# A change to a kernel

A Trainium2 kernel in raw Bass. Each change is traced through the code before it is run; then its result is given, and at the end why.

## The inputs

From the reference program:

~~~python
D_MODEL = 1024
BATCH = 1
SEQ = 1024
DEPTH = 1
CHUNK = 64
HEAD_DIM = 64
SB_HEADS = D_MODEL // 4 // HEAD_DIM
SB_WIDTH = SB_HEADS * HEAD_DIM
SB_BLOCK = 128
LRU_WIDTH = D_MODEL // 2
LRU_BLOCKS = 8
LRU_BLOCK_DIM = LRU_WIDTH // LRU_BLOCKS
LRU_C = 8.0
CONV_WIDTH = 4
SWA_HEADS = D_MODEL // 4 // HEAD_DIM
SWA_KV_HEADS = 2
SWA_GROUP = SWA_HEADS // SWA_KV_HEADS
SWA_WIDTH = SWA_HEADS * HEAD_DIM
SWA_KV_WIDTH = SWA_KV_HEADS * HEAD_DIM
WINDOW = 128
WINDOW_CHUNKS = WINDOW // CHUNK
REL_BUCKETS = 32
REL_MAX_DIST = 128
D_MIX = SB_WIDTH + LRU_WIDTH + SWA_WIDTH
D_IN = 3 * SB_WIDTH + 2 * LRU_WIDTH + SWA_WIDTH + 2 * SWA_KV_WIDTH
D_FF = 4 * D_MODEL
EPS = 1e-6
NEG_INF = -1e30
kernel_name = "hymba_style_sb_rglru_swa_encoder"
_drawn_inputs = setup_inputs
def setup_inputs(seed: int = 0) -> dict:
    key = jax.random.key(seed)
    ks = jax.random.split(key, 20)
    f32 = jnp.float32
    L = DEPTH
    def nrm(k, shape, scale):
        return jax.random.normal(k, shape, f32) * scale
    def gain(k, shape):
        return 1.0 + 0.05 * jax.random.normal(k, shape, f32)
    a0 = jax.random.uniform(ks[10], (L, LRU_WIDTH), f32, 0.9, 0.999)
    return {
        "x": jax.random.normal(ks[0], (BATCH, SEQ, D_MODEL), f32),
        "g_pre_mix": gain(ks[1], (L, D_MODEL)),
        "w_in": nrm(ks[2], (L, D_MODEL, D_IN), D_MODEL ** -0.5),
        "conv_w": nrm(ks[3], (L, CONV_WIDTH, LRU_WIDTH), CONV_WIDTH ** -0.5),
        "conv_b": nrm(ks[4], (L, LRU_WIDTH), 0.01),
        "lru_wa": nrm(ks[5], (L, LRU_BLOCKS, LRU_BLOCK_DIM, LRU_BLOCK_DIM), LRU_BLOCK_DIM ** -0.5),
        "lru_ba": nrm(ks[6], (L, LRU_WIDTH), 0.01),
        "lru_wx": nrm(ks[7], (L, LRU_BLOCKS, LRU_BLOCK_DIM, LRU_BLOCK_DIM), LRU_BLOCK_DIM ** -0.5),
        "lru_bx": nrm(ks[8], (L, LRU_WIDTH), 0.01),
        "lru_lambda": jnp.log(a0) - jnp.log1p(-a0),
        "swa_sinks": nrm(ks[9], (L, SWA_HEADS), 0.5),
        "rel_bias": nrm(ks[11], (REL_BUCKETS, SWA_HEADS), 0.5),
        "g_group": gain(ks[12], (L, D_MIX)),
        "w_out": nrm(ks[13], (L, D_MIX, D_MODEL), D_MIX ** -0.5),
        "g_post_mix": gain(ks[14], (L, D_MODEL)),
        "g_pre_mlp": gain(ks[15], (L, D_MODEL)),
        "w_ff_in": nrm(ks[16], (L, D_MODEL, D_FF), D_MODEL ** -0.5),
        "w_ff_out": nrm(ks[17], (L, D_FF, D_MODEL), D_FF ** -0.5),
        "g_post_mlp": gain(ks[18], (L, D_MODEL)),
    }
def setup_inputs(seed=0):
    import zlib
    import numpy as np
    out = dict(_drawn_inputs(seed))
    spreads = {}
    factors = {'lru_ba': 41.591, 'lru_bx': 29.392, 'swa_sinks': 200.0}
    for name, (base, spread) in spreads.items():
        noise = np.random.default_rng([zlib.crc32(name.encode()), seed]).standard_normal(out[name].shape)
        drawn = base * np.exp(spread * noise) if base else spread * noise
        out[name] = __import__('jax').numpy.asarray(drawn.astype(out[name].dtype))
    for name, factor in factors.items():
        out[name] = (out[name] * factor).astype(out[name].dtype)
    return out
~~~

## The kernel

This version passes the check below. Parts that the changes do not touch are left out, as marked.

~~~python
import math
from contextlib import ExitStack
import numpy as np
import concourse.bass as bass
from concourse import mybir
F32 = mybir.dt.float32
F32R = mybir.dt.float32r
U32 = mybir.dt.uint32
ALU = mybir.AluOpType
ACT = mybir.ActivationFunctionType
AX_X = mybir.AxisListType.X
P = 128
BANK = 512
S = 1024
D = 1024
HEAD = 64
CHUNK = 64
DFF = 4 * D
LRU_TILES = 4
EPS = 1e-6
NEG_INF = -1e30
SIGN = 0x80000000
LRU_C = 8.0
CONV_WIDTH = 4
SCALE = 1.0 / math.sqrt(HEAD)
GELU_C = 2.0 * math.sqrt(2.0 / math.pi)
TOK = S // P
KD = D // P
HALVES = S // BANK
GRANULE = 256
IN_COLS = [768, 1024, 1280, 1536, 0, 256, 512, 1792, 2048]
N_IN = len(IN_COLS)
OUT_K = 4
N_OUT = 4
FF_STEP = 512
N_STEPS = DFF // FF_STEP
G0 = N_IN + N_OUT
REL_BUCKETS = 32
REL_SPAN = 3 * CHUNK - 1
def bucket_onehot():
    starts = [0, 1, 2, 3, 4, 5, 6, 7, 8, 12, 16, 23, 32, 46, 64, 91]
    table = np.zeros((REL_BUCKETS, REL_SPAN + 1), np.float32)
    for m in range(REL_SPAN):
        rel = m - (2 * CHUNK - 1)
        bucket = sum(abs(rel) >= s for s in starts) - 1
        table[bucket + (REL_BUCKETS // 2 if rel > 0 else 0), m] = 1.0
    return table
def encoder_layer(nc, x, g_pre_mix, w_in, conv_w, conv_b, lru_wa, lru_ba, lru_wx, lru_bx,
                  lru_lambda, swa_sinks, rel_bias, g_group, w_out, g_post_mix, g_pre_mlp,
                  w_ff_in, w_ff_out, g_post_mlp, onehot, out):
    h_dram = nc.dram_tensor("h_spill", [S, D], F32, kind="Internal").ap()
    rel_dram = nc.dram_tensor("rel_row", [4, REL_SPAN + 1], F32, kind="Internal").ap()
    with ExitStack() as ctx:
        K = 1024
        base = (nc.sbuf_base + 31) // 32 * 32
        ACT_AT, W_AT, STAGE_AT, Y_AT, X_AT, WORK_AT, CONST_AT = (
            base, base + 64 * K, base + 96 * K, base + 104 * K, base + 136 * K,
            base + 176 * K, base + 200 * K)
        cursor = [CONST_AT]
        def at(name, shape, offset, dt=F32):
            return nc.alloc_sbuf_tensor_at(name, shape, dt, offset=offset)
        def const(name, width):
            t = at(name, [P, width], cursor[0])
            cursor[0] += (4 * width + 31) // 32 * 32
            return t
        def sem(name):
            return ctx.enter_context(nc.semaphore(name))
        act_hi = at("act_hi", [P, KD, S], ACT_AT, F32R)
        act_lo = at("act_lo", [P, KD, S], ACT_AT + 32 * K, F32R)
        vtok = at("vtok", [P, TOK, 256], ACT_AT)
        cvtok = at("cvtok", [P, TOK, P], ACT_AT + 8 * K)
# ... lines 72 to 91 left out
        xr = at("xr", [P, 10, S], X_AT)
        f_hi = at("f_hi", [P, OUT_K, S], X_AT, F32R)
        f_lo = at("f_lo", [P, OUT_K, S], X_AT + 16 * K, F32R)
        relu = at("relu", [P, 2, S], X_AT + 32 * K)
        work = at("work", [P, 6, S], WORK_AT)
# ... lines 97 to 130 left out
        ps = ctx.enter_context(nc.psum_tensor("ps", [P, 8, BANK], F32))
# ... lines 132 to 167 left out
        grp_sq, grp_sum, grp_var, grp_rs0, mix_hi, mix_lo = (
            sem("grp_sq"), sem("grp_sum"), sem("grp_var"), sem("grp_rs0"),
            sem("mix_hi"), sem("mix_lo"))
        y_ready, y_added = sem("y_ready"), sem("y_added")
        xb_loaded = [sem(f"xb_loaded{i}") for i in range(2)]
        rows_loaded, y_scaled, h_ready, h_stored = (
# ... lines 174 to 176 left out
        h_loaded, out_scaled, out_ready, out_stored = (
            sem("h_loaded"), sem("out_scaled"), sem("out_ready"), sem("out_stored"))
        act_step, dve_step, pool_step = sem("act_step"), sem("dve_step"), sem("pool_step")
        f_squared = sem("f_squared")
        block = ctx.enter_context(nc.Block())
        def proj_tile(g, n):
            if g < 4:
                return xr[:, 2 * g + n, :]
            if g < 8:
                return y[:, 2 * (g - 4) + n, :]
            return xr[:, 8 + n, :]
        sq_t = [y[:, 0, :], y[:, 1, :]]
        sk_t = [y[:, 2, :], y[:, 3, :]]
        sv_t = [y[:, 4, :], y[:, 5, :]]
        cq_t = [y[:, 6, :], y[:, 7, :]]
        ck_t, cv_t = xr[:, 8, :], xr[:, 9, :]
        o_t = [work[:, 0, :], work[:, 1, :], *[xr[:, 4 + c, :] for c in range(LRU_TILES)],
               work[:, 2, :], work[:, 3, :]]
        def w_slot(t, slot, kind):
            v = t[:, slot, :]
            return (v.rearrange("p (k n) -> p k n", k=KD) if kind == "in"
                    else v.rearrange("p (k n) -> p k n", k=OUT_K))
        GROUPS = ((2, 3, 4, 5), (6, 7), (0, 1))
        Y0 = 6 * TOK
        N_EARLY = 9
        def bank_out(n):
            return 5 if n < N_EARLY else 4 + n % 4
        def early(s):
            return max(0, N_EARLY * (s - 2) // (len(SB) - 2))
        def banks_out(n):
            return TOK * (n if n <= 2 else 2 * n - 2)
        def tile_copied(g, n):
            return 4 * g + 3 + n
        def slot_free(eng, g, q=None, m=None):
            if q is None:
                if 2 <= g < N_IN + 2:
                    eng.wait_ge(proj_ready, 4 * (g - 1))
                elif g >= N_IN + 2:
                    eng.wait_ge(y_ready, banks_out(g - 1 - N_IN))
            elif m == 1:
                eng.wait_ge(y_ready, Y0 + 16 * q)
            elif m < 4:
                eng.wait_ge(hid_ready, 8 * q + 4 * (m - 1))
            else:
                eng.wait_ge(y_ready, Y0 + 16 * q + 8)
        SB = [(p, half, j, max(0, P * j - BANK * half))
              for p in range(2) for half in range(HALVES)
              for j in reversed(range(4 * (half + 1)))]
        def first_of_chain(s):
            return s == 0 or SB[s][:2] != SB[s - 1][:2]
        def last_of_chain(s):
            return s == len(SB) - 1 or SB[s][:2] != SB[s + 1][:2]
        def chain_of(s):
            return 2 * SB[s][0] + SB[s][1]
        def diagonal(s):
            return SB[s][2] * P >= SB[s][1] * BANK
        def masked(eng, s, raw, on_diagonal):
            if diagonal(s):
                eng.wait_ge(on_diagonal, sum(diagonal(r) for r in range(s + 1)))
            else:
                eng.wait_ge(raw, s + 1)
        def carries(s):
            return sum(not last_of_chain(r) for r in range(s + 1))
        def adds(s):
            return sum(not first_of_chain(r) for r in range(s + 1))
        SPLIT_STEP = next((s for s in range(len(SB)) if early(s) >= TOK), len(SB))
        @block.sync
        def _(sp):
            def half_granule(dst, src, piece, slot):
                if not (isinstance(piece, int) and piece < 2):
                    sp.wait_ge(w_lo_ready, piece - 1)
                sp.dma_start(dst, src).then_inc(stage_loaded[slot], 16)
            def load_in(g, w, col):
                for s in range(2):
                    half_granule(stage[:, s, :].rearrange("p (k n) -> p k n", k=4),
                                 w[BANK * s:BANK * (s + 1), bass.ds(col, GRANULE)]
                                 .rearrange("(k p) n -> p k n", p=P), 2 * g + s, s)
            def load_out(g, w, rows, col):
                for s in range(2):
                    half_granule(stage[:, s, :].rearrange("p (k n) -> p k n", k=2),
                                 w[bass.ds(rows[s], 2 * P), col:col + BANK]
                                 .rearrange("(k p) n -> p k n", p=P), 2 * g + s, s)
            for half in range(2):
                for i in range(4 * half, 4 * half + 4):
                    sp.dma_start(y[:, i, :], x[0, P * i:P * (i + 1), :])\
                        .then_inc(x_loaded[half], 16)
                load_in(half, w_in[0], IN_COLS[half])
            for g in range(2, N_IN):
                load_in(g, w_in[0], IN_COLS[g])
                if g == 2:
# ... lines 267 to 271 left out
            for n in range(2):
                load_out(N_IN + n, w_out[0], (2 * P, 4 * P), 512 * n)
            load_out(N_IN + 2, w_out[0], (6 * P, 0), 0)
            load_out(N_IN + 3, w_out[0], (6 * P, 0), 512)
            sp.wait_ge(expo_ready, len(SB))
            for i in range(4):
                sp.dma_start(x_again[:, i, :], x[0, P * i:P * (i + 1), :])\
# ... lines 279 to 311 left out
        N_CONST_LOADS = 10
        @block.gpsimd
        def _(pool):
            n = [0]
            def after(ins):
                n[0] += 1
                ins.then_inc(pool_step, 1)
                pool.wait_ge(pool_step, n[0])
# ... lines 320 to 341 left out
            def sum_squares(grp, tiles):
                pool.wait_ge(grp_sq, sum(len(x) for x in GROUPS[:grp + 1]))
                while len(tiles) > 1:
                    for a, b in zip(tiles[0::2], tiles[1::2]):
                        ins = nc.gpsimd.tensor_tensor(a, a, b, ALU.add)
                        if len(tiles) > 2:
                            after(ins)
                    tiles = tiles[0::2]
                ins.then_inc(sq_summed, 1)
# ... lines 351 to 356 left out
            def keep_before(t):
                return nc.gpsimd.affine_select(out=t, in_=t, compare_op=ALU.is_gt, fill=0.0,
                                               base=0, pattern=[[0, 2], [1, P]],
                                               channel_multiplier=-1)
            def weights_mask(s):
                if diagonal(s):
                    b, c0 = s % 2, SB[s][3]
                    pool.wait_ge(w_raw, s + 1)
                    keep_before(sb_w[:, b, :, c0:c0 + P]).then_inc(w_masked, 1)
# ... lines 366 to 387 left out
        def _(pe):
            def three_passes(dst, stat, mov, first, last):
                nc.tensor.matmul(dst, stat[0], mov[0], start=first, stop=False)
                nc.tensor.matmul(dst, stat[0], mov[1], start=False, stop=False)
                return nc.tensor.matmul(dst, stat[1], mov[0], start=False, stop=last)
            def turn_inputs(first, half):
                for k in range(KD):
# ... lines 395 to 403 left out
                    for i in range(4):
                        mm = nc.tensor.transpose(ps[:, 4 + t % 4, P * i:P * (i + 1)],
                                                 y[:, 4 * half + i, P * k:P * (k + 1)], ident[:, :])
                    mm.then_inc(xt_ready, 1)
            def feature_major(slot, n, half, last_inc, first=None, g=None):
                whi, wlo = w_slot(w_hi, slot, "in"), w_slot(w_lo, slot, "in")
                for k in range(KD):
# ... lines 411 to 416 left out
                    mm = three_passes(ps[:, 2 * n + half, :],
                                      (whi[:, k, cols], wlo[:, k, cols]),
                                      (act_hi[:, k, toks], act_lo[:, k, toks]),
                                      k == 0, k == KD - 1)
                mm.then_inc(last_inc, 1)
            def first_granule(first, g, inc):
                turn_inputs(first, 0)
# ... lines 424 to 426 left out
                feature_major(g % 2, 0, 1, inc, first, g)
                pe.wait_ge(rstd_ready, 1 if first == 0 else 6)
                if first == 0:
                    pe.wait_ge(tables_ready, 1)
                for i in range(TOK):
                    mm = nc.tensor.matmul(ps[:, 6 + i // 4, P * (i % 4):P * (i % 4 + 1)],
                                          rstd[:, i:i + 1].to_broadcast([P, P]), ident[:, :],
                                          start=True, stop=True)
                mm.then_inc(rs_spread, 1)
                feature_major(g % 2, 1, 1, inc)
            def token_major(slot, a_hi, a_lo, s, ks, bank, first=0, last=OUT_K - 1):
                whi, wlo = w_slot(w_hi, slot, "out"), w_slot(w_lo, slot, "out")
                for k in ks:
                    toks = slice(P * s, P * (s + 1))
                    mm = three_passes(ps[:, bank, :],
                                      (a_hi[:, k, toks], a_lo[:, k, toks]),
                                      (whi[:, k, :], wlo[:, k, :]), k == first, k == last)
                return mm
            pe.wait_ge(flip_ready, 1)
            def gates(c):
                pe.wait_ge(conv_ready, c + 1)
                if c == 0:
                    pe.wait_ge(gate_w_loaded, 16 * 16)
                    pe.wait_ge(band_copied, 1)
                else:
                    pe.wait_ge(gate_sig, 2 * c)
                for m in range(2):
                    for half in range(HALVES):
                        mm = nc.tensor.matmul(ps[:, 4 + 2 * m + half, :], gate_w[:, m, c, :],
                                              work[:, 0, BANK * half:BANK * (half + 1)],
                                              start=True, stop=True)
                mm.then_inc(gates_ready, 1)
            first_granule(0, 0, proj_ready)
            pe.wait_ge(consts_loaded, 16 * N_CONST_LOADS)
            nc.tensor.matmul(ps[0:4, 4, 0:REL_SPAN + 1], rel_c[0:REL_BUCKETS, :], onehot_c,
                             start=True, stop=True).then_inc(rel_summed, 1)
            for g in range(1, N_IN):
                pe.wait_ge(w_lo_ready, 2 * (g + 1))
                for half in range(HALVES):
# ... lines 466 to 475 left out
            def group_sums(grp, bank, squares):
                pe.wait_ge(sq_summed, grp + 1)
                for i in range(TOK):
                    mm = nc.tensor.matmul(ps[:, bank, i:i + 1], squares[:, P * i:P * (i + 1)],
                                          ones[:, :], start=i == 0, stop=True,
                                          skip_group_check=True)
                mm.then_inc(grp_sum, 1)
            def turn_v():
                for i in range(TOK):
                    for a in range(2):
                        mm = nc.tensor.transpose(ps[:, 4 + i // 2, 256 * (i % 2) + P * a:
                                                    256 * (i % 2) + P * (a + 1)],
                                                 sv_t[a][:, P * i:P * (i + 1)], ident[:, :])
                mm.then_inc(v_turned, 1)
                for i in range(TOK):
                    mm = nc.tensor.transpose(ps[:, 2 + i // 4, P * (i % 4):P * (i % 4 + 1)],
                                             cv_t[:, P * i:P * (i + 1)], ident[:, :])
                mm.then_inc(v_turned, 1)
            def window_scores(h):
                kv, qt = h // 2, cq_t[h % 2]
                rows = slice(HEAD * kv, HEAD * (kv + 1))
                b = 2 * (h % 2)
                if h == 0:
                    pe.wait_ge(proj_copied, 4 * N_IN)
                if h == 1:
                    pe.wait_ge(v_copied, 6)
                if h >= 2:
                    pe.wait_ge(win_max, h - 1)
                for c in range(2 * TOK):
                    i, e = divmod(c, 2)
                    lo = max(0, CHUNK * (c - 1))
                    off = P - min(P, CHUNK * (c + 1) - lo)
                    mm = nc.tensor.matmul(
                        ps[CHUNK * e:CHUNK * (e + 1), b + i // 4,
                           P * (i % 4) + off:P * (i % 4 + 1)],
                        qt[rows, CHUNK * c:CHUNK * (c + 1)], ck_t[rows, lo:CHUNK * (c + 1)],
                        start=True, stop=True)
                mm.then_inc(win_scores, 1)
            def window_turn(h):
                pe.wait_ge(win_probs, h + 1)
                if h == 0:
                    pe.wait_ge(grp_var, 1)
                if h >= 1:
                    pe.wait_ge(win_pt, h)
                for i in range(TOK):
                    mm = nc.tensor.transpose(ps[:, 4 + i // 4, P * (i % 4):P * (i % 4 + 1)],
                                             swa_p[:, h % 2, i, :], ident[:, :])
                mm.then_inc(win_turned, 1)
            def window_out(h):
                pe.wait_ge(win_pt, h + 1)
                if h == 0:
                    pe.wait_ge(cv_shifted, 3)
                if h == 2:
                    pe.wait_ge(win_copied, 1)
                kv = h // 2
                for c in range(2 * TOK):
                    i, e = divmod(c, 2)
                    v = cvtok if e else cvshift
                    mm = nc.tensor.matmul(
                        ps[HEAD * (h % 2):HEAD * (h % 2 + 1), 6 + i // 4,
                           P * (i % 4) + CHUNK * e:P * (i % 4) + CHUNK * (e + 1)],
                        v[:, i, HEAD * kv:HEAD * (kv + 1)],
                        swa_pt[:, h % 2, i, CHUNK * e:CHUNK * (e + 1)], start=True, stop=True)
                mm.then_inc(win_out, 1)
            window_scores(0)
            turn_v()
            window_scores(1)
            group_sums(0, 4, xr[:, 0, :])
            for h in range(4):
                window_turn(h)
                if h < 2:
                    window_scores(h + 2)
                window_out(h)
            def scores(s):
                p, half, j, c0 = SB[s]
                if s < 2:
                    pe.wait_ge(win_max, 4)
                else:
                    pe.wait_ge(w_raw, s - 1)
                for a in range(2):
                    rows = slice(HEAD * a, HEAD * (a + 1))
                    mm = nc.tensor.matmul(ps[:, 2 * (s % 2) + a, c0:],
                                          sk_t[p][rows, P * j:P * (j + 1)],
                                          sq_t[p][rows, BANK * half + c0:BANK * (half + 1)],
                                          start=True, stop=False, skip_group_check=True)
                mm.then_inc(z_ready, 1)
            def exponents(s):
                c0 = SB[s][3]
                pe.wait_ge(log_lo, s + 1)
                for a in range(2):
                    for part in (sb_hi, sb_lo):
                        mm = nc.tensor.matmul(ps[:, 2 * (s % 2) + a, c0:], neg_tri[:, :],
                                              part[:, s % 2, a, c0:], start=False,
                                              stop=part is sb_lo, skip_group_check=True)
                mm.then_inc(expo_ready, 1)
            def carry(s):
                c0 = SB[s][3]
                if adds(s):
                    pe.wait_ge(carry_copied, adds(s))
                elif s == 0:
                    pe.wait_ge(win_copied, 2)
                for a in range(2):
                    for part in (sb_hi, sb_lo):
                        mm = nc.tensor.matmul(ps[:, 6 + a, c0:], neg_ones[:, :],
                                              part[:, s % 2, a, c0:],
                                              start=first_of_chain(s) and part is sb_hi,
                                              stop=part is sb_lo, skip_group_check=True)
                mm.then_inc(carry_ready, 1)
            def weighted(s):
                p, half, j, c0 = SB[s]
                masked(pe, s, w_raw, w_masked)
                if first_of_chain(s):
                    if chain_of(s):
                        pe.wait_ge(o_copied, chain_of(s))
                    else:
                        pe.wait_ge(win_pt, 4)
                for a in range(2):
                    mm = nc.tensor.matmul(
                        ps[HEAD * a:HEAD * (a + 1), 4, c0:],
                        vtok[:, j, P * p + HEAD * a:P * p + HEAD * (a + 1)],
                        sb_w[:, s % 2, a, c0:], start=first_of_chain(s),
                        stop=last_of_chain(s), skip_group_check=True)
                mm.then_inc(pv_done, 1)
            def recurrent_out(n):
                g, s = divmod(n, TOK)
                if s == 0:
                    pe.wait_ge(w_lo_ready, 2 * (N_IN + g + 1))
                if n == 0:
                    pe.wait_ge(mix_lo, 4)
                    pe.wait_ge(grp_var, 2)
                elif n < N_EARLY:
                    pe.wait_ge(y_added, n)
                elif n < N_EARLY + 4:
                    if n == N_EARLY:
                        pe.wait_ge(y_added, N_EARLY)
                        pe.wait_ge(carry_copied, adds(len(SB) - 1))
                    if bank_out(n) == 4:
                        pe.wait_ge(o_copied, 4)
                else:
                    pe.wait_ge(y_added, n - 3)
                token_major((N_IN + g) % 2, f_hi, f_lo, s, range(OUT_K), bank_out(n))\
                    .then_inc(y_ready, 1)
            scores(0)
            pe.wait_ge(neg_ready, 2)
            for s in range(len(SB)):
                if s + 1 < len(SB):
                    scores(s + 1)
                exponents(s)
                if not last_of_chain(s):
                    carry(s)
                if s:
                    weighted(s - 1)
                if s == 2:
                    group_sums(1, 5, work[:, 4, :])
                for n in range(early(s), early(s + 1)):
                    recurrent_out(n)
            weighted(len(SB) - 1)
            for n in range(N_EARLY, 2 * TOK):
                recurrent_out(n)
            group_sums(2, 0, work[:, 4, :])
            for g in range(2, N_OUT):
                slot = (N_IN + g) % 2
                pe.wait_ge(w_lo_ready, 2 * (N_IN + g + 1))
                pe.wait_ge(mix_lo, KD)
                for s in range(TOK):
                    n = banks_out(g) + 2 * s
                    for part in range(2):
                        pe.wait_ge(y_added, n + part - 3)
                        token_major(slot, act_hi, act_lo, s, (2 * part, 2 * part + 1),
                                    bank_out(n + part), first=2 * part, last=2 * part + 1)\
                            .then_inc(y_ready, 1)
            def mlp_step(q, first):
                for a in range(2):
                    g = G0 + 4 * q + a
                    if first and a == 0:
                        first_granule(2 * KD, G0, hid_ready)
                        continue
                    pe.wait_ge(w_lo_ready, 2 * (g + 1))
                    for half in range(HALVES):
                        for n in range(2):
                            pe.wait_ge(hid_relu, 4 * q + 2 * a + n - 1)
                            feature_major((G0 + a) % 2, n, half, hid_ready)
                for c in range(2):
                    slot = (G0 + c) % 2
                    g = G0 + 4 * q + 2 + c
                    pe.wait_ge(w_lo_ready, 2 * (g + 1))
                    def bank_free(s):
                        pe.wait_ge(y_added, Y0 + 16 * q + 8 * c + s - 3)
                    if c == 0:
                        for s in range(2):
                            if s == 0:
                                pe.wait_ge(hid_lo, 4 * q + 3)
                            bank_free(s)
                            token_major(slot, f_hi, f_lo, s, range(OUT_K - 1), 4 + s % 4)
                        pe.wait_ge(hid_lo, 4 * q + 4)
                        for s in range(2):
                            token_major(slot, f_hi, f_lo, s, [OUT_K - 1], 4 + s % 4)\
                                .then_inc(y_ready, 1)
                    for s in range(2 if c == 0 else 0, TOK):
                        bank_free(s)
                        token_major(slot, f_hi, f_lo, s, range(OUT_K), 4 + s % 4)\
                            .then_inc(y_ready, 1)
            mlp_step(0, True)
            with pe.Fori(1, N_STEPS) as q:
                mlp_step(q, False)
        @block.scalar
        def _(act):
            n_step = [0]
            def after(ins):
                n_step[0] += 1
                ins.then_inc(act_step, 1)
                act.wait_ge(act_step, n_step[0])
            def split_hi(g, slot, q=None, m=None):
                slot_free(act, g, q, m)
                for s in range(2):
                    act.wait_ge(stage_loaded[s], 16 * (g + 1))
                    nc.scalar.copy(w_hi[:, slot, 1024 * s:1024 * (s + 1)], stage[:, s, :])\
                        .then_inc(w_hi_ready, 1)
            n_squares = [0]
            def squares(i, junk):
                if n_squares[0]:
                    act.wait_ge(sumsq_ready, n_squares[0])
                n_squares[0] += 1
                nc.scalar.activation(junk, y[:, i, :], ACT.Square,
                                     accum_out=sumsq[:, i:i + 1]).then_inc(sumsq_ready, 1)
            def first_rsqrt(cols, ready):
                act.wait_ge(sumsq_ready, n_squares[0])
                if n_squares[0] > TOK:
                    act.wait_ge(rs0_ready, ready - 1)
                    act.wait_ge(rstd_ready, ready - 1)
                after(nc.scalar.activation(ln_var[:, cols], sumsq[:, cols], ACT.Ln,
                                           scale=1.0 / D, bias=eps_c[:, :]))
                nc.scalar.activation(rs0[:, cols], ln_var[:, cols], ACT.Exp, scale=-0.5)\
                    .then_inc(rs0_ready, 1)
            def spread_copy():
                act.wait_ge(rs_spread, spread_copy.n)
                nc.scalar.copy(rs_row[:, :], ps[:, 6:8, :].rearrange("p b n -> p (b n)"))\
                    .then_inc(rs_row_ready, 1)
                spread_copy.n += 1
            spread_copy.n = 1
            def group_rsqrt(grp):
                cols = slice(TOK * grp, TOK * (grp + 1))
                act.wait_ge(grp_var, grp + 1)
                after(nc.scalar.activation(ln_var[:, cols], var[:, cols], ACT.Ln))
                nc.scalar.activation(rs0[:, cols], ln_var[:, cols], ACT.Exp, scale=-0.5)\
                    .then_inc(grp_rs0, 1)
            def round_inputs(first, half, gain):
                for k in range(KD):
                    t = first + KD * half + k
                    act.wait_ge(xt_ready, t + 1)
                    nc.scalar.activation(act_hi[:, k, BANK * half:BANK * (half + 1)],
                                         ps[:, 4 + t % 4, :], ACT.Copy, scale=gain[:, k:k + 1])\
                        .then_inc(u_hi_ready, 1)
# ... lines 729 to 814 left out
            def window_exp(h):
                b = h % 2
                act.wait_ge(win_max, h + 1)
                nc.scalar.activation(swa_p[:, b], swa_p[:, b], ACT.Exp).then_inc(win_exp, 1)
                nc.scalar.activation(sink_e[:, TOK * b:TOK * (b + 1)],
                                     m_row[:, TOK * b:TOK * (b + 1)], ACT.Exp, scale=-1.0,
                                     bias=sink_c[:, h:h + 1]).then_inc(win_exp, 1)
# ... lines 822 to 842 left out
            def weights_exp(s):
                c0 = SB[s][3]
                act.wait_ge(expo_ready, s + 1)
                if s >= 2:
                    act.wait_ge(pv_done, s - 1)
                nc.scalar.activation(sb_w[:, s % 2, :, c0:],
                                     ps[:, 2 * (s % 2):2 * (s % 2) + 2, c0:], ACT.Exp)\
                    .then_inc(w_raw, 1)
            def output_copy(s):
                p, half = SB[s][:2]
                act.wait_ge(pv_done, s + 1)
                nc.scalar.copy(o_t[p][:, BANK * half:BANK * (half + 1)], ps[:, 4, :])\
                    .then_inc(o_copied, 1)
# ... lines 856 to 893 left out
            for j in range(4):
# ... lines 895 to 897 left out
                first_rsqrt(slice(2 * j, 2 * j + 2), 2 + j)
            act.wait_ge(y_ready, Y0)
            round_inputs(2 * KD, 0, g_pre_mlp_c)
            for i in range(TOK):
# ... lines 902 to 906 left out
            def hidden(q, n):
                act.wait_ge(hid_relu, 4 * q + n + 1)
                act.wait_ge(y_ready, Y0 + 16 * q)
                nc.scalar.activation(f_hi[:, n, :], relu[:, n % 2, :], ACT.Square)\
                    .then_inc(hid_hi, 1)
            def mlp_step(q, last):
                g = G0 + 4 * q
                split_hi(g + 1, (G0 + 1) % 2, q, 1)
                hidden(q, 0)
                hidden(q, 1)
                split_hi(g + 2, G0 % 2, q, 2)
                hidden(q, 2)
                hidden(q, 3)
                split_hi(g + 3, (G0 + 1) % 2, q, 3)
                if not last:
                    split_hi(g + 4, G0 % 2, q, 4)
# ... lines 923 to 933 left out
        def _(dve):
            n_step = [0]
            def after(ins):
                n_step[0] += 1
                ins.then_inc(dve_step, 1)
                dve.wait_ge(dve_step, n_step[0])
            def split_lo(g, slot):
                for s in range(2):
                    dve.wait_ge(w_hi_ready, 2 * g + s + 1)
                    cols = slice(1024 * s, 1024 * (s + 1))
                    nc.vector.tensor_tensor(w_lo[:, slot, cols], stage[:, s, :],
                                            w_hi[:, slot, cols].bitcast(F32), ALU.subtract)\
                        .then_inc(w_lo_ready, 1)
            def newton(cols):
                v, r0, t, r = var[:, cols], rs0[:, cols], rs_t[:, cols], rstd[:, cols]
                after(nc.vector.tensor_tensor(t, r0, r0, ALU.mult))
                after(nc.vector.tensor_tensor(t, t, v, ALU.mult))
                after(nc.vector.tensor_scalar(t, t, -0.5, 1.5, ALU.mult, ALU.add))
                return nc.vector.tensor_tensor(r, r0, t, ALU.mult)
            def rsqrt(cols, ready):
                dve.wait_ge(rs0_ready, ready)
                after(nc.vector.tensor_scalar(var[:, cols], sumsq[:, cols], 1.0 / D, EPS,
                                              ALU.mult, ALU.add))
                newton(cols).then_inc(rstd_ready, 1)
                dve.wait_ge(rstd_ready, ready)
            def group_variance(grp, bank):
                cols = slice(TOK * grp, TOK * (grp + 1))
                dve.wait_ge(grp_sum, grp + 1)
                nc.vector.tensor_scalar(var[:, cols], ps[:, bank, 0:TOK],
                                        1.0 / (P * len(GROUPS[grp])), EPS, ALU.mult, ALU.add)\
                    .then_inc(grp_var, 1)
            def group_rsqrt(grp):
                dve.wait_ge(grp_rs0, grp + 1)
                after(newton(slice(TOK * grp, TOK * (grp + 1))))
            def rest_inputs(first, half, gain):
                for k in range(KD):
                    t = first + KD * half + k
                    dve.wait_ge(u_hi_ready, t + 1)
                    toks = slice(BANK * half, BANK * (half + 1))
                    nc.vector.scalar_tensor_tensor(
                        out=act_lo[:, k, toks], in0=ps[:, 4 + t % 4, :], scalar=gain[:, k:k + 1],
                        in1=act_hi[:, k, toks].bitcast(F32), op0=ALU.mult, op1=ALU.subtract)\
                        .then_inc(u_lo_ready, 1)
# ... lines 977 to 999 left out
                def tap(w):
                    return conv_w_c[:, LRU_TILES * w + c:LRU_TILES * w + c + 1]
# ... lines 1002 to 1009 left out
            def recurrent_input(c):
                a, b, cc, dd, e = (work[:, 0, :], xr[:, c, :], work[:, 1, :], work[:, 2, :],
                                   work[:, 3, :])
                dve.wait_ge(gate_sig, 2 * c + 2)
                after(nc.vector.tensor_tensor(cc, cc, a, ALU.mult))
                dve.wait_ge(decay_ready, 2 * c + 2)
                after(nc.vector.tensor_tensor(e, b, b, ALU.mult))
                nc.vector.scalar_tensor_tensor(out=dd, in0=e, scalar=1.0, in1=dd, op0=ALU.add,
                                               op1=ALU.mult).then_inc(one_minus, 1)
            def recurrent_scan(c):
                a, b, cc, dd, poly = (work[:, 0, :], xr[:, c, :], work[:, 1, :], work[:, 2, :],
                                      work[:, 4, :])
                gate = xr[:, 4 + c, :]
                dve.wait_ge(gelu_sig, c + 1)
                nc.vector.tensor_tensor(gate, gate, poly, ALU.mult).then_inc(gelu_used, 1)
                dve.wait_ge(root_ready, c + 1)
                after(nc.vector.tensor_tensor(dd, dd, cc, ALU.mult))
                after(nc.vector.tensor_tensor_scan(a, b, dd, 0.0, ALU.mult, ALU.add))
                dve.wait_ge(gelu_used, c + 1)
                nc.vector.tensor_tensor(gate, gate, a, ALU.mult).then_inc(lru_done, 1)
            def copy_scaled(g, half, n):
                dve.wait_ge(proj_ready, 4 * g + 2 * half + n + 1)
                toks = slice(BANK * half, BANK * (half + 1))
                src = ps[:, 2 * n + half, :]
                scale = SCALE if g in (4, 7) else 1.0
                if g < 7 or g == 8:
                    parts = [(proj_tile(g, n)[:, toks], slice(0, P))]
                else:
                    rows = slice(HEAD * n, HEAD * (n + 1))
                    parts = [(cq_t[0][rows, toks], slice(0, HEAD)),
# ... lines 1040 to 1044 left out
                ins.then_inc(proj_copied, 1)
            for g in range(N_IN):
                recurring = 3 <= g < 3 + LRU_TILES
                copy_scaled(g, 0, 0)
# ... lines 1049 to 1058 left out
            def shift_v():
                dve.wait_ge(v_copied, 6)
                nc.vector.memset(cvshift[0:CHUNK, 0, :], 0.0).then_inc(cv_shifted, 1)
                nc.vector.tensor_copy(cvshift[0:CHUNK, 1:TOK, :], cvtok[CHUNK:P, 0:TOK - 1, :])\
                    .then_inc(cv_shifted, 1)
                nc.vector.tensor_copy(cvshift[CHUNK:P, :, :], cvtok[0:CHUNK, :, :])\
                    .then_inc(cv_shifted, 1)
            def window_max(h):
                b = h % 2
                s = swa_p[:, b]
                m = m_row[:, TOK * b:TOK * (b + 1)]
                dve.wait_ge(win_scores, h + 1)
                if h >= 2:
                    dve.wait_ge(win_turned, h - 1)
                band = bias_band[:, P * h:P * (h + 1)].unsqueeze(1)
                scores = ps[:, 2 * b:2 * b + 2, :].rearrange("p b n -> p (b n)")\
                    .rearrange("p (i k) -> p i k", k=P)
                if h == 0:
                    dve.wait_ge(band_copied, 1)
                nc.vector.memset(s[0:CHUNK, 0, 0:CHUNK], NEG_INF)
                nc.vector.tensor_tensor(s[0:CHUNK, 0, CHUNK:P], scores[0:CHUNK, 0, CHUNK:P],
                                        band[0:CHUNK, 0, CHUNK:P], ALU.add)
                nc.vector.tensor_tensor(s[CHUNK:P, 0, :], scores[CHUNK:P, 0, :],
                                        band[CHUNK:P, 0, :], ALU.add)
                after(nc.vector.tensor_tensor(s[:, 1:, :], scores[:, 1:, :],
                                              band.to_broadcast([P, TOK - 1, P]), ALU.add))
                after(nc.vector.tensor_reduce(m, s, AX_X, ALU.max))
                after(nc.vector.tensor_scalar(m, m, sink_c[:, h:h + 1], None, ALU.max))
                nc.vector.tensor_tensor(s, s, m.unsqueeze(2).to_broadcast([P, TOK, P]),
                                        ALU.subtract).then_inc(win_max, 1)
            def window_norm(h):
                b = h % 2
                s = swa_p[:, b]
                d = den[:, TOK * b:TOK * (b + 1)]
                dve.wait_ge(win_exp, 2 * h + 2)
                after(nc.vector.tensor_reduce(d, s, AX_X, ALU.add))
                after(nc.vector.tensor_tensor(d, d, sink_e[:, TOK * b:TOK * (b + 1)], ALU.add))
                after(nc.vector.reciprocal(d, d))
                nc.vector.tensor_tensor(s, s, d.unsqueeze(2).to_broadcast([P, TOK, P]),
                                        ALU.mult).then_inc(win_probs, 1)
            def rest_group(n, k, hi, lo, at_k):
                dve.wait_ge(mix_hi, n + 1)
                nc.vector.scalar_tensor_tensor(
                    out=lo[:, at_k, :], in0=o_t[k], scalar=g_group_c[:, k:k + 1],
                    in1=hi[:, at_k, :].bitcast(F32), op0=ALU.mult, op1=ALU.subtract)\
                    .then_inc(mix_lo, 1)
            window_max(0)
            shift_v()
            window_max(1)
            group_variance(0, 4)
            for h in range(4):
                window_norm(h)
                if h == 0:
                    group_rsqrt(0)
                if h < 2:
                    window_max(h + 2)
                rest_group(h, h + 2, f_hi, f_lo, h)
            def minus_abs(s):
                c0 = SB[s][3]
                dve.wait_ge(z_ready, s + 1)
                nc.vector.tensor_scalar(sb_e[:, s % 2, :, c0:].bitcast(U32),
                                        ps[:, 2 * (s % 2):2 * (s % 2) + 2, c0:].bitcast(U32),
                                        SIGN, None, ALU.bitwise_or).then_inc(z_abs, 1)
            def recurrent_row(n):
                g, s = divmod(n, TOK)
                dve.wait_ge(y_ready, n + 1)
                dst = (y_early if s < 4 else y)[:, s, BANK * g:BANK * (g + 1)]
                nc.vector.tensor_scalar(dst, ps[:, bank_out(n), :], rstd[:, s:s + 1], None,
                                        ALU.mult).then_inc(y_added, 1)
            minus_abs(0)
            for s in range(len(SB)):
                c0 = SB[s][3]
                dve.wait_ge(sp_ln, s + 1)
                if s >= 2:
                    dve.wait_ge(carry_ready, carries(s - 2))
                    dve.wait_ge(expo_ready, s - 1)
                nc.vector.scalar_tensor_tensor(
                    out=sb_l[:, s % 2, :, c0:], in0=ps[:, 2 * (s % 2):2 * (s % 2) + 2, c0:],
                    scalar=0.0, in1=sb_e[:, s % 2, :, c0:], op0=ALU.max, op1=ALU.add)\
                    .then_inc(log_raw, 1)
                if not first_of_chain(s):
                    c1 = SB[s - 1][3]
                    dve.wait_ge(log_raw, s + 1)
                    dve.wait_ge(carry_copied, adds(s))
                    z = ps[:, 2 * (s % 2):2 * (s % 2) + 2, c1:]
                    nc.vector.tensor_tensor(z, z, sb_carry[:, :, c1:], ALU.add)\
                        .then_inc(carry_added, 1)
                if s + 1 < len(SB):
                    minus_abs(s + 1)
                dve.wait_ge(log_hi, s + 1)
                nc.vector.tensor_tensor(sb_lo[:, s % 2, :, c0:], sb_l[:, s % 2, :, c0:],
                                        sb_hi[:, s % 2, :, c0:].bitcast(F32), ALU.subtract)\
                    .then_inc(log_lo, 1)
                if s:
                    for n in range(early(s - 1), early(s)):
                        recurrent_row(n)
                if s == 3:
                    group_variance(1, 5)
                if s == 5:
                    group_rsqrt(1)
                if s == SPLIT_STEP:
                    split_lo(N_IN + 2, N_IN % 2)
            for i, n in enumerate(range(early(len(SB) - 1), 2 * TOK)):
                recurrent_row(n)
                if i < 4:
                    rest_group(4 + i, (6, 7, 0, 1)[i], act_hi, act_lo, i)
            if SPLIT_STEP == len(SB):
                split_lo(N_IN + 2, N_IN % 2)
            group_variance(2, 0)
            group_rsqrt(2)
            def scaled_row(i, row_g, inc):
                row = y[:, i, :]
                nc.vector.scalar_tensor_tensor(out=row, in0=row, scalar=rstd[:, i:i + 1],
                                               in1=row_g, op0=ALU.mult, op1=ALU.mult)\
                    .then_inc(inc, 1)
            def norm_pair(j, ready, inc):
                rsqrt(slice(2 * j, 2 * j + 2), ready)
                for i in (2 * j, 2 * j + 1):
                    scaled_row(i, work[:, 4, :], inc)
            for g in range(2, N_OUT):
                cols = slice(BANK * (g % 2), BANK * (g % 2 + 1))
                for s in range(TOK):
                    for grp in (1, 2):
                        n = banks_out(g) + 2 * s + grp - 1
                        dve.wait_ge(y_ready, n + 1)
                        if grp == 2 or s >= 4:
                            dve.wait_ge(y_added, n)
                        nc.vector.scalar_tensor_tensor(
                            out=y[:, s, cols], in0=ps[:, bank_out(n), :],
                            scalar=rstd[:, TOK * grp + s:TOK * grp + s + 1],
                            in1=(y_early if grp == 1 and s < 4 else y)[:, s, cols],
                            op0=ALU.mult, op1=ALU.add).then_inc(y_added, 1)
                    if g == 3 and s % 2 and s > 1:
                        if s == 3:
                            dve.wait_ge(rows_loaded, 16)
                        norm_pair(s // 2 - 1, s // 2 + 1, y_scaled)
                if g < N_OUT - 1:
                    split_lo(N_IN + g + 1, (N_IN + g + 1) % 2)
                else:
                    split_lo(G0, G0 % 2)
            norm_pair(3, 5, y_scaled)
# ... lines 1200 to 1204 left out
            def hidden(q, n, start):
                b = n % 2
                dve.wait_ge(hid_ready, 8 * q + 4 * (n // 2) + 3 + n % 2)
                if not (start and n < 2):
                    dve.wait_ge(hid_hi, 4 * q + n - 1)
                    dve.wait_ge(hid_lo, 4 * q + n - 1)
                nc.vector.scalar_tensor_tensor(
                    out=relu[:, b, :], in0=ps[:, 2 * b:2 * b + 2, :].rearrange("p b n -> p (b n)"),
                    scalar=0.0, in1=rs_row[:, :], op0=ALU.max, op1=ALU.mult).then_inc(hid_relu, 1)
                dve.wait_ge(hid_relu, 4 * q + n + 1)
                nc.vector.tensor_tensor(f_sq[:, b, :], relu[:, b, :], relu[:, b, :], ALU.mult)\
                    .then_inc(f_squared, 1)
                dve.wait_ge(f_squared, 4 * q + n + 1)
                dve.wait_ge(hid_hi, 4 * q + n + 1)
                nc.vector.tensor_tensor(f_lo[:, n, :], f_sq[:, b, :],
                                        f_hi[:, n, :].bitcast(F32), ALU.subtract)\
                    .then_inc(hid_lo, 1)
            def add_y(q, c, s, start):
                cols = slice(BANK * c, BANK * (c + 1))
                dve.wait_ge(y_ready, Y0 + 16 * q + 8 * c + s + 1)
                if start:
                    nc.vector.tensor_copy(y[:, s, cols], ps[:, 4 + s % 4, :])\
                        .then_inc(y_added, 1)
                else:
                    nc.vector.tensor_tensor(y[:, s, cols], ps[:, 4 + s % 4, :], y[:, s, cols],
                                            ALU.add).then_inc(y_added, 1)
            def mlp_step(q, start=False, last=False):
# ... lines 1232 to 1243 left out
                for s in range(TOK):
                    add_y(q, 1, s, start)
                    if last and s % 2 and s > 1:
                        norm_pair(s // 2 - 1, 6 + s // 2, out_scaled)
            mlp_step(0, start=True)
# ... lines 1249 to 1253 left out
INPUTS = ["x", "g_pre_mix", "w_in", "conv_w", "conv_b", "lru_wa", "lru_ba", "lru_wx", "lru_bx",
          "lru_lambda", "swa_sinks", "rel_bias", "g_group", "w_out", "g_post_mix", "g_pre_mlp",
          "w_ff_in", "w_ff_out", "g_post_mlp"]
def kernel(**inputs):
# ... lines 1258 to 1261 left out
    for name in [*INPUTS, "onehot"]:
        a = bucket_onehot() if name == "onehot" else np.ascontiguousarray(inputs[name])
        arrays[f"in_{name}"] = a
        args.append(nc.dram_tensor(f"in_{name}", a.shape, mybir.dt.from_np(a.dtype),
                                   kind="ExternalInput").ap())
    out = nc.dram_tensor("out", (1, S, D), F32, kind="ExternalOutput").ap()
# ... lines 1268 to 1271 left out
~~~

## The check

Each version is built for the chip and then run in the instruction-level simulator with its race detector on. The run must end, and the outputs must be finite and agree with the reference within bounds. A version can fail by a data race, a semaphore race, a deadlock, NaN or inf, wrong values, a read of memory that it has not written, or a refusal by the build. The simulator fills memory that was never written with NaN and refuses most reads of bytes that still belong to an earlier tile.

## Change 1, to the kernel above

~~~diff
--- before.py
+++ after.py
@@ -32,6 +32,7 @@
 N_IN = len(IN_COLS)
 OUT_K = 4
 N_OUT = 4
+FILL_BANKS = 13
 FF_STEP = 512
 N_STEPS = DFF // FF_STEP
 G0 = N_IN + N_OUT
@@ -198,11 +199,6 @@
                     else v.rearrange("p (k n) -> p k n", k=OUT_K))
         GROUPS = ((2, 3, 4, 5), (6, 7), (0, 1))
         Y0 = 6 * TOK
-        N_EARLY = 9
-        def bank_out(n):
-            return 5 if n < N_EARLY else 4 + n % 4
-        def early(s):
-            return max(0, N_EARLY * (s - 2) // (len(SB) - 2))
         def banks_out(n):
             return TOK * (n if n <= 2 else 2 * n - 2)
         def tile_copied(g, n):
@@ -239,6 +235,25 @@
             return sum(not last_of_chain(r) for r in range(s + 1))
         def adds(s):
             return sum(not first_of_chain(r) for r in range(s + 1))
+        FILL = [([], []) for _ in SB]
+        FILL_FROM = 3
+        N_EARLY = 0
+        k = 0
+        for s in range(FILL_FROM, len(SB)):
+            for slot in range(2):
+                for _ in range(2 if slot == 0 or s % 3 else 1):
+                    if slot and k == 0 or N_EARLY == FILL_BANKS:
+                        break
+                    FILL[s][slot].append((N_EARLY, k))
+                    k = (k + 1) % OUT_K
+                    if k == 0:
+                        N_EARLY += 1
+                        break
+        assert k == 0
+        def bank_out(n):
+            return 5 if n < N_EARLY else 4 + n % 4
+        def early(s):
+            return sum(k == OUT_K - 1 for slots in FILL[:s] for slot in slots for _, k in slot)
         SPLIT_STEP = next((s for s in range(len(SB)) if early(s) >= TOK), len(SB))
         @block.sync
         def _(sp):
@@ -541,11 +556,12 @@
             turn_v()
             window_scores(1)
             group_sums(0, 4, xr[:, 0, :])
+            window_scores(2)
             for h in range(4):
                 window_turn(h)
-                if h < 2:
-                    window_scores(h + 2)
                 window_out(h)
+                if h == 0:
+                    window_scores(3)
             def scores(s):
                 p, half, j, c0 = SB[s]
                 if s < 2:
@@ -596,11 +612,13 @@
                         sb_w[:, s % 2, a, c0:], start=first_of_chain(s),
                         stop=last_of_chain(s), skip_group_check=True)
                 mm.then_inc(pv_done, 1)
-            def recurrent_out(n):
+            def recurrent_out(n, ks=range(OUT_K)):
                 g, s = divmod(n, TOK)
-                if s == 0:
+                if s == 0 and ks[0] == 0:
                     pe.wait_ge(w_lo_ready, 2 * (N_IN + g + 1))
-                if n == 0:
+                if ks[0]:
+                    pass
+                elif n == 0:
                     pe.wait_ge(mix_lo, 4)
                     pe.wait_ge(grp_var, 2)
                 elif n < N_EARLY:
@@ -613,13 +631,16 @@
                         pe.wait_ge(o_copied, 4)
                 else:
                     pe.wait_ge(y_added, n - 3)
-                token_major((N_IN + g) % 2, f_hi, f_lo, s, range(OUT_K), bank_out(n))\
-                    .then_inc(y_ready, 1)
+                mm = token_major((N_IN + g) % 2, f_hi, f_lo, s, ks, bank_out(n))
+                if ks[-1] == OUT_K - 1:
+                    mm.then_inc(y_ready, 1)
             scores(0)
             pe.wait_ge(neg_ready, 2)
             for s in range(len(SB)):
                 if s + 1 < len(SB):
                     scores(s + 1)
+                for n, k in FILL[s][0]:
+                    recurrent_out(n, [k])
                 exponents(s)
                 if not last_of_chain(s):
                     carry(s)
@@ -627,8 +648,8 @@
                     weighted(s - 1)
                 if s == 2:
                     group_sums(1, 5, work[:, 4, :])
-                for n in range(early(s), early(s + 1)):
-                    recurrent_out(n)
+                for n, k in FILL[s][1]:
+                    recurrent_out(n, [k])
             weighted(len(SB) - 1)
             for n in range(N_EARLY, 2 * TOK):
                 recurrent_out(n)
@@ -1106,12 +1127,14 @@
             shift_v()
             window_max(1)
             group_variance(0, 4)
-            for h in range(4):
+            window_norm(0)
+            group_rsqrt(0)
+            window_norm(1)
+            for h in range(2, 4):
+                window_max(h)
+                rest_group(h - 2, h, f_hi, f_lo, h - 2)
+            for h in range(2, 4):
                 window_norm(h)
-                if h == 0:
-                    group_rsqrt(0)
-                if h < 2:
-                    window_max(h + 2)
                 rest_group(h, h + 2, f_hi, f_lo, h)
             def minus_abs(s):
                 c0 = SB[s][3]
@@ -1143,15 +1166,14 @@
                     z = ps[:, 2 * (s % 2):2 * (s % 2) + 2, c1:]
                     nc.vector.tensor_tensor(z, z, sb_carry[:, :, c1:], ALU.add)\
                         .then_inc(carry_added, 1)
+                for n in range(early(s - 1) if s else 0, early(s)):
+                    recurrent_row(n)
                 if s + 1 < len(SB):
                     minus_abs(s + 1)
                 dve.wait_ge(log_hi, s + 1)
                 nc.vector.tensor_tensor(sb_lo[:, s % 2, :, c0:], sb_l[:, s % 2, :, c0:],
                                         sb_hi[:, s % 2, :, c0:].bitcast(F32), ALU.subtract)\
                     .then_inc(log_lo, 1)
-                if s:
-                    for n in range(early(s - 1), early(s)):
-                        recurrent_row(n)
                 if s == 3:
                     group_variance(1, 5)
                 if s == 5:
~~~

### Trace

**Step 1. The hunks.**
1. `FILL_BANKS = 13`, a new constant.
2. The old `N_EARLY = 9`, `bank_out` and `early` are removed.
3. `FILL` is built over `SB`; `N_EARLY`, `bank_out`, `early` are redefined, and `SPLIT_STEP` follows them.
4. PE: `window_scores(2)` moves before the head loop and `window_scores(3)` after `window_out(0)`; PSUM banks 0-3, `win_scores`, `win_max`.
5. `recurrent_out(n, ks)` issues part of a bank 5 chain; `y_ready` is raised only by k = 3.
6. The PE step loop issues fills before `exponents(s)` and after `weighted(s - 1)`.
7. DVE: norms, maxima and `rest_group` of the window heads are reordered; `swa_p`, `m_row`, `den`, `mix_lo`.
8. DVE: `recurrent_row` moves before `minus_abs(s + 1)`.

**Step 2. The FILL table.** `SB` has 2 × (4 + 8) = 24 steps. By hand:
- s=3: (0,0),(0,1) in slot 0 and (0,2) in slot 1, since 3 % 3 = 0. s=4: (0,3), N_EARLY=1, and slot 1 breaks on `slot and k == 0`.
- s=5: all of n=1. s=6 and 7: n=2. s=8: n=3. s=9 and 10: n=4. s=11: n=5.
- s=12 and 13: n=6. s=14: n=7. s=15 and 16: n=8. s=17: n=9. s=18 and 19: n=10. s=20: n=11. s=21 and 22: n=12, giving N_EARLY=13.
- s=23: nothing.

`assert k == 0` holds. `early(s)` counts finished chains in steps below s: early(5)=1, early(15)=8, early(22)=12, early(23)=13. `SPLIT_STEP` becomes 15.

**Step 3. Window heads on PE.** Does `window_scores(2)` overwrite banks 0 and 1 too soon? It waits `win_max` 1, raised by the last DVE instruction of `window_max(0)`, after that call's PSUM reads. `window_scores(3)` waits `win_max` 2 and writes banks 2 and 3, read by `window_max(1)`. Both are ordered.

**Step 4. Window heads on DVE.** `window_max(2)` waits `win_scores` 3 and `win_turned` 1. PE issues scores(2) before the loop and turn(0) needs `win_probs` 1 and `grp_var` 1, both raised earlier on DVE. `window_max(3)` waits `win_scores` 4 and `win_turned` 2; turn(1) needs `win_probs` 2, now raised by `window_norm(1)` ahead of it, and `win_pt` 1. The m_row slot rewritten by `window_max(2)` was read by `window_exp(0)`, covered by `dve.wait_ge(win_exp, 2 * h + 2)` in norm(0). ACT's order here is left out; no printed wait forms a cycle. `rest_group` runs for n = 0, 1 (as `h - 2`) and n = 2, 3: four increments of `mix_lo`.

**Step 5. First fill.** At s=3 PE waits `mix_lo` 4 and `grp_var` 2 before `exponents(3)`. Could `grp_var` 2 depend on exponents(3)? DVE raises it at s=3 after log_lo(3). That needs z_ready 5 for `minus_abs(4)`, and scores(4) is issued before the fill. It also needs grp_sum 2, issued by `group_sums(1, 5, ...)` at PE s=2. Nothing there needs exponents(3), so the stall ends. Bank 5 has then been read by `group_variance(1, 5)`.

**Step 6. Fill against row.** n=1 begins at PE s=5 and waits `y_added` 1. Row 0 runs at DVE s=5, as early(4)=0 and early(5)=1, before log_lo(5). It waits `y_ready` 1, from PE s=4. At a middle trip, n=7 begins at s=14 and needs row 6, which DVE runs at s=14 since early(14)=7. The last, n=12, begins at s=21 and needs row 11 at DVE s=21. A chain never begins in the step in which its predecessor ended, so the ring does not close here.

Could moving the row ahead of `minus_abs(s + 1)` starve ACT? PE's step s-1 needs w_raw for step s-2. scores(s+1) already requires `w_raw` s, that is weights_exp(s-1), so ACT must perform that before it can use z_abs of s+1. No printed line makes a cycle.

**Step 7. Split chains and weights.** Within bank 5, k=0 starts and k=3 stops; matmuls placed between target other banks. A `first_mm` clears only its own bank, so the partial sum survives, as the Trainium skill's PSUM page states. Granule 11 is split into slot 1 at DVE s=15, after row 7 has waited `y_ready` 8; all readers of slot 1 for n=0..7 have finished. n=8 at PE s=15 waits `w_lo_ready` 22, which granule 10 supplies; its split is not in the printed DVE lines from the window on, and belongs to the left-out part.

**Step 8. After the step loop, PE.** n = 13, 14, 15 go to banks 5, 6, 7. n=13 waits `y_added` 13 and the carry copies. Bank 4 is now first reused by n=16 in the g=2 loop, without an explicit `o_copied` wait. The preceding `pe.wait_ge(mix_lo, KD)` would stand in for it, since the rest of `o_t[1]` can only be taken after its copy. That makes the count of `mix_lo` decisive.

**Step 9. Who raises mix_lo to 8?** `KD = D // P` = 8. Step 4 gave four. The others come from this unchanged DVE loop:

`for i, n in enumerate(range(early(len(SB) - 1), 2 * TOK)):` with `if i < 4: rest_group(4 + i, (6, 7, 0, 1)[i], act_hi, act_lo, i)`.

Before the change early(23) was 9·21 // 22 = 8, so the range was 8..15, eight trips, and `rest_group` ran for 4, 5, 6, 7: total 8. Now early(23) = 13, so the range is 13, 14, 15: three trips. `rest_group` runs for 4, 5 and 6 only. The trip i=3 that handled `o_t[1]` no longer exists. `mix_lo` stops at 7.

**Step 10. The consequence.** PE finishes n=15 and `group_sums(2, 0, ...)`, then reaches g=2: `pe.wait_ge(w_lo_ready, 24)` can be met, and `pe.wait_ge(mix_lo, KD)` never is. DVE passes `group_variance(2, 0)` and `group_rsqrt(2)`, then waits for `y_ready` 17 at the first g=2 row; only PE raises it, after the blocked wait. `rest_group` is the only printed increment of `mix_lo`, and the old count was exactly 8.

**Step 11. Weighing.** The PSUM reuse, the split chains and the reordered window work close on printed waits. The lost fourth trip does not depend on timing: every schedule leaves `mix_lo` at 7 against a wait for 8. No earlier fault is shown by the printed lines. The forecast is a hang, with PE waiting on `mix_lo` and DVE on `y_ready`.

Verdict before the run: it deadlocks (chance of passing: 3 in 100).

### Result

The version deadlocked.

~~~text
DeadlockException: Deadlock detected!
simulate(): machine quiescent with 7 timeline(s) still parked — deadlock:
  The program has branches, so an instruction said to be still to come may never run.
  Core 0: PE is stuck at I-2337 (EventSemaphore, just before kernel.py:405): mix_lo (Sem175) is 7 and must be >= 8. Everything found on this core that adds to it has run; DVE I-5097 (TensorScalarPtr, kernel.py:1122) is the last in program order.
  Core 0: SP is stuck at I-177 (EventSemaphore, just before kernel.py:298): mix_lo (Sem175) is 7 and must be >= 8. Everything found on this core that adds to it has run; DVE I-5097 (TensorScalarPtr, kernel.py:1122) is the last in program order.
  Core 0: PL is stuck at I-443 (TensorTensor, kernel.py:394): y_scaled (Sem181) is 0 and must be >= 1. DVE I-5189 (TensorScalarPtr, kernel.py:1193) would add 1, but comes 48 instructions after I-5110, where DVE is stuck; 7 more instructions would add to it.
  Core 0: DVE is stuck at I-5110 (TensorScalarPtr, kernel.py:1208): y_ready (Sem176) is 16 and must be >= 17. PE I-2343 (Matmult, kernel.py:407) would add 1, but comes 6 instructions after I-2337, where PE is stuck; 63 more instructions would add to it.
  Core 0: ACT is stuck at I-4124 (EventSemaphore, just before kernel.py:713): y_ready (Sem176) is 16 and must be >= 32. PE I-2343 (Matmult, kernel.py:407) would add 1, but comes 6 instructions after I-2337, where PE is stuck; 63 more instructions would add to it.
~~~

## Trying a fix

Steps 9 and 10 found this fault. The message puts `mix_lo` at 7 with 8 required, for PE and for SP; DVE waits for `y_ready` 17, ACT for 32, and Pool for `y_scaled` 1. The repair must supply the fourth `rest_group` without another row.

~~~diff
--- before.py
+++ after.py
@@ -1181,6 +1181,8 @@
                 if s == SPLIT_STEP:
                     split_lo(N_IN + 2, N_IN % 2)
-            for i, n in enumerate(range(early(len(SB) - 1), 2 * TOK)):
-                recurrent_row(n)
+            late = range(early(len(SB) - 1), 2 * TOK)
+            for i in range(max(4, len(late))):
+                if i < len(late):
+                    recurrent_row(late[i])
                 if i < 4:
                     rest_group(4 + i, (6, 7, 0, 1)[i], act_hi, act_lo, i)
~~~

The loop now makes four trips: rows 13 to 15 keep their order, and `rest_group(7, 1, ...)` raises `mix_lo` to 8, which releases PE and SP. ACT, stuck at `y_ready` 32, has likely passed its eighth `mix_hi`. The new risk lies behind the stall: bank 4 is reused at n=16 with only the `mix_lo` wait to order it after `output_copy`, through ACT and DVE. That chain looks sound, so a pass is likely. Chance of passing: 87 in 100.

The patched version passed the check.

The pass confirms the lost `rest_group` call as the cause; the patched version was not run on a chip. The patch cures the fault: it adds no wait, row or order beyond the missing call, and it keeps every hunk. The forecast's "only the `mix_lo` wait" is too strong: before n=16 `group_sums(2, 0, ...)` also waits for `sq_summed` 3, behind Pool's wait for `grp_sq` 8, though the lines that raise `grp_sq` are left out. The remark on `mix_hi` was a guess at left-out lines.

## Why change 1 failed

The deciding rule is that the increments of a count must reach the value its wait asks for; it comes from the code and the message. Before the change, eight leftover rows covered the four trips that `if i < 4` silently needs. A chip would hang too: the Trainium skill's page on debugging hangs lists unsatisfiable semaphore waits as a cause of hangs (not run).

The trace in hindsight. The forecast of the trace was right. Step 9 decided it, and step 10 followed the lost trip to the blocked waits.

The result also settles that steps 3 to 6 hide no earlier stall: the run had got past the window heads and the fills. Steps 4, 7 and 8 leaned on left-out lines: ACT's window order, the split of granule 10, and the order of `mix_hi` after the copy of `o_t[1]`. Step 11's claim that the PSUM reuse, the split chains and the window work close on printed waits was therefore too strong. The patched version keeps the bank 4 reuse of step 8 and passed the check.

To carry over. When a change alters a tuning count such as `N_EARLY`, or a helper such as `early`, recompute the trip count of every unchanged loop whose bounds use it, and check that fixed work hung on its first trips (`if i < 4`) still runs often enough for the waits that count it.
